# A change to a kernel

A Trainium2 kernel in Tile. Each change is traced through the code before it is run; then its result is given, and at the end why.

## The inputs

From the reference program:

~~~python
D_MODEL = 1024
BATCH = 1
SEQ = 512
DEPTH = 2
HEAD_DIM = 64
N_Q_HEADS = 8
N_KV_HEADS = 2
GQA_GROUP = N_Q_HEADS // N_KV_HEADS
WINDOW = 128
ROPE_THETA = 10000.0
RET_HEADS = 4
RET_QK_DIM = 128
RET_V_DIM = 2 * RET_QK_DIM
RET_CHUNK = 128
RET_THETA = 10000.0
D_FF = 4 * D_MODEL
EPS = 1e-6
ATT_Q = N_Q_HEADS * HEAD_DIM
ATT_KV = N_KV_HEADS * HEAD_DIM
RET_QK = RET_HEADS * RET_QK_DIM
RET_V = RET_HEADS * RET_V_DIM
SPLIT_SIZES = (ATT_Q, ATT_KV, ATT_KV, RET_QK, RET_QK, RET_V, RET_V, D_MODEL, D_MODEL)
W_IN = sum(SPLIT_SIZES)
SPLIT_POINTS = tuple(int(v) for v in np.cumsum(SPLIT_SIZES)[:-1])
kernel_name = "hybrid_swa_sink_retention_gated"
_drawn_inputs = setup_inputs
def setup_inputs(seed: int = 0) -> dict:
    key = jax.random.key(seed)
    ks = jax.random.split(key, 12)
    f32 = jnp.float32
    def nrm(k, shape, fan_in):
        return jax.random.normal(k, shape, f32) * (fan_in ** -0.5)
    return {
        "x": jax.random.normal(ks[0], (BATCH, SEQ, D_MODEL), f32),
        "g_mix": 1.0 + 0.05 * jax.random.normal(ks[1], (DEPTH, D_MODEL), f32),
        "w_in": nrm(ks[2], (DEPTH, D_MODEL, W_IN), D_MODEL),
        "sinks": 0.5 * jax.random.normal(ks[3], (DEPTH, N_Q_HEADS), f32),
        "w_a": nrm(ks[4], (DEPTH, ATT_Q, D_MODEL), ATT_Q),
        "w_b": nrm(ks[5], (DEPTH, RET_V, D_MODEL), RET_V),
        "w_out": nrm(ks[6], (DEPTH, D_MODEL, D_MODEL), D_MODEL),
        "g_mlp": 1.0 + 0.05 * jax.random.normal(ks[7], (DEPTH, D_MODEL), f32),
        "w_up": nrm(ks[8], (DEPTH, D_MODEL, D_FF), D_MODEL),
        "w_down": nrm(ks[9], (DEPTH, D_FF, D_MODEL), D_FF),
        "g_final": 1.0 + 0.05 * jax.random.normal(ks[10], (D_MODEL,), f32),
    }
def setup_inputs(seed=0):
    import zlib
    import numpy as np
    out = dict(_drawn_inputs(seed))
    spreads = {}
    factors = {'sinks': 7.584}
    for name, (base, spread) in spreads.items():
        noise = np.random.default_rng([zlib.crc32(name.encode()), seed]).standard_normal(out[name].shape)
        drawn = base * np.exp(spread * noise) if base else spread * noise
        out[name] = __import__('jax').numpy.asarray(drawn.astype(out[name].dtype))
    for name, factor in factors.items():
        out[name] = (out[name] * factor).astype(out[name].dtype)
    return out
~~~

## The kernel

This version passes the check below. Parts that the changes do not touch are left out, as marked.

~~~python
from contextlib import ExitStack
from functools import partial
import numpy as np
import concourse.bass as bass
import concourse.tile as tile
from concourse import mybir
from concourse._compat import with_exitstack
from concourse.masks import make_identity
F32 = mybir.dt.float32
F32R = mybir.dt.float32r
AF = mybir.ActivationFunctionType
ALU = mybir.AluOpType
AX = mybir.AxisListType
PSUM = bass.MemoryType.PSUM
P = 128
T = 512
D = 1024
KD = D // P
DEPTH = 2
NB = T // P
HEAD_DIM = 64
N_Q = 8
N_KV = 2
RET_HEADS = 4
RET_QK = 128
RET_V = 256
D_FF = 4096
EPS = 1e-6
MASKED = -3.0e38
O_Q = 0
O_K = O_Q + N_Q * HEAD_DIM
O_V = O_K + N_KV * HEAD_DIM
O_RQ = O_V + N_KV * HEAD_DIM
O_RK = O_RQ + RET_HEADS * RET_QK
O_RV = O_RK + RET_HEADS * RET_QK
O_RG = O_RV + RET_HEADS * RET_V
O_GA = O_RG + RET_HEADS * RET_V
O_GB = O_GA + D
N_IN = 46
UNIT = 1024
WARM = 10
PACE = 0.8
DEEP = 3
DELAY = 2
ASIDE = 48
FIRST_WIDE, LAST_WIDE = 6, 32
BETWEEN = (0, 2, 4, 5)
PARKED = (("w_b", 0), ("w_b", 2), ("w_out", 2), ("w_out", 4), ("w_out", 6))
H = T // 2
CROSSED = (0, 1, 4, 5, 2, 3, 6, 7)
def unit_order():
    def plain(name, *at):
        return [(name, i) for i in range(*at)]
    def pairs(src, *firsts):
        return [("pair", j, part, src) for j in firsts for part in range(4)]
    order = plain("w_in", 26) + plain("w_a", 4) + plain("w_in", 26, 46)
    order += pairs("w_b", 0, 2) + plain("w_b", 4, 8)
    order += plain("w_out", 2) + pairs("w_out", 2, 4, 6)
    for what, q, i in mlp_sequence():
        if what == "first":
            order += plain("w_up", 4)
        elif what == "pair":
            order += pairs("w_up", 8 * q + 2 * i)
        elif what == "down":
            order += plain("w_down", 8 * q + 2 * i, 8 * q + 2 * i + 2)
        else:
            order += plain("w_down", 8 * q, 8 * q + 8)
    return order
def mlp_sequence():
    seq = [("first", 0, 0), ("pair", 0, 2), ("pair", 0, 3)]
    for q in range(3):
        for i in range(4):
            seq += [("down", q, i), ("pair", q + 1, i)]
    return seq + [("last", 3, 0)]
def wide(chunk):
    return FIRST_WIDE <= chunk < LAST_WIDE
class Slots:
    def __init__(self, tiles):
        self.free = [[(t, i) for i in range(4)] for t in tiles]
    def one(self):
        part = [f for f in self.free if 0 < len(f) < 4]
        f = min(part, key=len) if part else next(f for f in self.free if f)
        return f.pop(0)
    def four(self):
        i = next(i for i, f in enumerate(self.free) if len(f) == 4)
        got, self.free[i] = self.free[i], []
        return got[0][0], got
    def give(self, *slots):
        for s in slots:
            own = [f for f in self.free if f and f[0][0] is s[0]]
            if own:
                own[0].append(s)
            else:
                next(f for f in self.free if not f).append(s)
def view(slot):
    return slot[0][:, slot[1], :]
@with_exitstack
def decoder(ctx, tc, xT, x_first, w_in, w_a, w_b, w_out, w_up, w_down, tables, decay, band, triangles, g_last, out):
    nc = tc.nc
    weights = {"w_in": w_in, "w_a": w_a, "w_b": w_b, "w_out": w_out, "w_up": w_up, "w_down": w_down}
    const = ctx.enter_context(tc.tile_pool(name="const", bufs=1))
    wpool = ctx.enter_context(tc.tile_pool(name="wpool", bufs=3))
    tmp = ctx.enter_context(tc.tile_pool(name="tmp", bufs=6))
    small = ctx.enter_context(tc.tile_pool(name="small", bufs=6))
    dram = ctx.enter_context(tc.tile_pool(name="dram", bufs=1, space=bass.MemoryType.DRAM))
    ps_mm = ctx.enter_context(tc.tile_pool(name="ps_mm", bufs=5, space=PSUM))
    ps_aux = ctx.enter_context(tc.tile_pool(name="ps_aux", bufs=3, space=PSUM))
    def f32(ap):
        return ap.bitcast(F32)
    def temp(name="t"):
        return tmp.tile([P, T], F32, tag="t", name=name)
    def big(name, dtype=F32):
        return tmp.tile([P, 2, T], dtype, tag="big", name=name, bufs=7)
    def bank(pool, name):
        return pool.tile([P, T], F32, tag=pool.name, name=name)
    n_gain, n_sink = 2 * DEPTH * KD, DEPTH * N_Q
    little_x = const.tile([P, P + KD * T], F32, name="x")
    gain = little_x[:, P - n_gain : P]
    sink = little_x[:, P - n_gain - n_sink : P - n_gain]
    eps, half, keep = (little_x[:, a : a + n] for a, n in ((0, 1), (8, N_KV), (16, P // 2)))
    keep = keep.bitcast(mybir.dt.uint8)
    x = little_x[:, P:].rearrange("p (k t) -> p k t", t=T)
    slots = Slots([const.tile([P, 4, T], F32R, name=f"r{i}") for i in range(14)])
    spill, aside = (dram.tile([P, KD, T], F32, name=n) for n in ("spill", "aside"))
    order = [(layer, *u) for layer in range(DEPTH) for u in unit_order()]
    raws, parts, homes = {}, {}, []
    state = {"next": 0, "loaded": 0, "split": 0}
    def halves(i):
        return (slice(0, UNIT // 2), slice(UNIT // 2, UNIT)) if i < 3 else (slice(0, UNIT),)
    last_low = []
    def raw_tile():
        return wpool.tile([P, UNIT], F32, tag="raw", name="raw")
    x_next = [1]
    def load_x():
        k = x_next[0]
        x_next[0] += 1
        nc.sync.dma_start(x[:, k, :], xT[:, k, :])
    def load_until(n):
        while state["loaded"] < min(n, len(order)):
            i = state["loaded"]
            layer, name, j = order[i][:3]
            if name == "pair":
                load_part(i)
            else:
                raws[i] = raw_tile()
                for at in halves(i):
                    queue = nc.scalar if i == 0 and at.start == 0 else nc.sync
                    queue.dma_start(raws[i][:, at], weights[name][layer, j][:, at])
                    if i < 3:
                        load_x()
            state["loaded"] += 1
    LEFT, RIGHT = slice(0, UNIT // 2), slice(UNIT // 2, UNIT)
    park = {at: dram.tile([P, 4, T], F32, name="park_%s_%d" % at) for at in PARKED}
    def is_parked(i):
        return order[i][1] == "pair" and (order[i][4], order[i][2]) in park
    def load_part(i):
        layer, _, j, part, src = order[i]
        one, two = (weights[src][layer, j + a] for a in range(2))
        if is_parked(i):
            sums = park[src, j]
            raws[i] = raw_tile()
            sides = ((one[:, LEFT], sums[:, 0, :]), (sums[:, 1, :], one[:, RIGHT]), (sums[:, 2, :], sums[:, 3, :]), (two[:, LEFT],))
            for side, part_of in zip((LEFT, RIGHT), sides[part]):
                nc.sync.dma_start(raws[i][:, side], part_of)
            return
        if part == 0:
            raws[i] = raw_tile()
            nc.sync.dma_start(raws[i][:, LEFT], one[:, LEFT])
            raws[i + 3] = raw_tile()
            nc.sync.dma_start(raws[i + 3], two)
        elif part == 1:
            raws[i] = big("raw2").rearrange("p a t -> p (a t)")
            nc.sync.dma_start(raws[i][:, RIGHT], one[:, RIGHT])
    def raws_ahead(layer, src, j):
        two = [big("ahead").rearrange("p a t -> p (a t)") for _ in range(2)]
        for b, w in enumerate(two):
            nc.sync.dma_start(w, weights[src][layer, j + b])
        return two
    def sums_ahead(src, j, two):
        w1, w2 = two
        s1 = temp("ahead1")
        nc.vector.tensor_tensor(s1, w2[:, RIGHT], w2[:, LEFT], ALU.add)
        nc.vector.tensor_tensor(w2[:, RIGHT], w1[:, LEFT], w2[:, RIGHT], ALU.subtract)
        nc.vector.tensor_tensor(w1[:, LEFT], s1, w1[:, LEFT], ALU.subtract)
        nc.vector.tensor_tensor(w1[:, RIGHT], w1[:, RIGHT], w1[:, LEFT], ALU.subtract)
        for n, part in enumerate((s1, w1[:, LEFT], w2[:, RIGHT], w1[:, RIGHT])):
            nc.sync.dma_start(park[src, j][:, n, :], part)
    def add_part(i):
        part = order[i][3]
        if part == 0:
            w2 = raws[i + 3]
            nc.vector.tensor_tensor(raws[i][:, RIGHT], w2[:, RIGHT], w2[:, LEFT], ALU.add)
        elif part == 1:
            w1 = raws[i - 1]
            nc.vector.tensor_tensor(raws[i][:, LEFT], w1[:, RIGHT], w1[:, LEFT], ALU.subtract)
        elif part == 2:
            raws[i] = big("raw3").rearrange("p a t -> p (a t)")
            w1, w2, z2 = raws[i - 2], raws[i + 1], raws[i - 1]
            nc.vector.tensor_tensor(raws[i][:, LEFT], w1[:, LEFT], w2[:, RIGHT], ALU.subtract)
            nc.vector.tensor_tensor(raws[i][:, RIGHT], z2[:, RIGHT], z2[:, LEFT], ALU.subtract)
    def split_until(n):
        while state["split"] < min(n, len(order)):
            i = state["split"]
            load_until(i + 3)
            paired = order[i][1] == "pair"
            if paired and not is_parked(i):
                add_part(i)
            raw = raws[i]
            if homes and i >= len(order) - len(homes):
                home = homes[len(order) - 1 - i]
                hi, lo = (home[:, 2 * a : 2 * a + 2, :].rearrange("p a t -> p (a t)") for a in range(2))
            else:
                first = (ASIDE, ASIDE) if paired else (0, 0)
                if paired and order[i][4] == "w_up" and wide(order[i][2]):
                    first = (ASIDE, 0)
                hi, lo = (
                    wpool.tile([P, UNIT + P], F32R, tag=n, name=n)[:, a : a + UNIT] for n, a in zip(("hi", "lo"), first)
                )
            for at in (LEFT,) if paired and order[i][3] == 3 else halves(i):
                if i == 0 and at.start == 0:
                    nc.vector.tensor_copy(hi[:, at], raw[:, at])
                else:
                    nc.scalar.activation(hi[:, at], raw[:, at], AF.Copy)
                last_low[:] = [nc.vector.tensor_tensor(lo[:, at], raw[:, at], f32(hi[:, at]), ALU.subtract).ins]
            raws.pop(i - 3 if paired and not is_parked(i) else i, None)
            parts[i] = (hi, lo)
            state["split"] += 1
    def unit(name, layer):
        i = state["next"]
        assert order[i][:2] == (layer, name), (order[i], layer, name)
        state["next"] += 1
        split_until(i + 3)
        return parts.pop(i)
    nc.sync.dma_start(little_x[:, P - n_gain - n_sink : P + T], x_first)
    load_until(3)
    load_x()
    ones = const.tile([P, P], F32R, name="ones")
    nc.vector.memset(f32(ones), 1.0)
    nc.scalar.activation(eps, f32(ones)[:, 0:1], AF.Sqrt)
    nc.scalar.activation(eps, f32(ones)[:, 0:1], AF.Copy, scale=EPS)
    warm = bank(ps_aux, "warm")
    for _ in range(WARM):
        nc.tensor.matmul(warm.rearrange("p (a b) -> p a b", b=P), ones, ones.unsqueeze(1).broadcast_to([P, 4, P]), start=True, stop=True)
    mask = const.tile([P, 2 * P], F32, name="mask")
    nc.sync.dma_start(mask, band)
    nc.sync.dma_start(keep, triangles)
    ident = const.tile([P, P], F32, name="ident")
    make_identity(nc, ident)
# ... lines 249 to 253 left out
    def products(ps, pairs, start, stop, resume=False):
        n = len(pairs)
        for i, ((ah, al), (bh, bl)) in enumerate(pairs):
            more = {"skip_group_check": True} if resume else {}
            nc.tensor.matmul(ps, ah, bh, start=start and i == 0, stop=False, **more)
            nc.tensor.matmul(ps, ah, bl, start=False, stop=False, **more)
            nc.tensor.matmul(ps, al, bh, start=False, stop=stop and i == n - 1, **more)
    def split(hi, lo, src, scale=None):
        if scale is None:
            nc.scalar.activation(hi, src, AF.Copy)
            nc.vector.tensor_tensor(lo, src, f32(hi), ALU.subtract)
        else:
            nc.scalar.activation(hi, src, AF.Copy, scale=scale)
            nc.vector.scalar_tensor_tensor(lo, src, scale, f32(hi), ALU.mult, ALU.subtract)
    xs, x_homes = [], []
    def new_input():
        x_homes[:] = [slots.four() for _ in range(KD // 2)]
        xs[:] = [(x_homes[k // 2][0][:, k % 2, :], x_homes[k // 2][0][:, 2 + k % 2, :]) for k in range(KD)]
    def old_input():
        for t in x_homes:
            slots.give(*t[1])
    background = []
    credit = [0.0]
    def advance(rate=1.0):
        credit[0] += rate
        while credit[0] >= 1.0:
            credit[0] -= 1.0
            while background:
                try:
                    next(background[0])
                    break
                except StopIteration:
                    background.pop(0)
    def drain():
        while background:
            advance()
    def chunk(name, layer, moving, evacuate, rate=1.0):
        hi, lo = unit(name, layer)
        n = len(moving)
        ps = bank(ps_mm, "mm")
        pairs = [((hi[:, k * P : (k + 1) * P], lo[:, k * P : (k + 1) * P]), moving[k]) for k in range(n)]
        advance(rate)
        products(ps, pairs[: n // 2], True, False)
        advance(rate)
        products(ps, pairs[n // 2 :], False, True)
        evacuate(ps)
    def group(name, layer, moving, evacuates, meanwhile=None):
        banks = [bank(ps_mm, "mm") for _ in range(4)]
        for u in range(4):
            hi, lo = unit(name, layer)
            for j in range(2):
                k = 2 * u + j
                for c, ps in enumerate(banks):
                    cols = slice(j * T + c * P, j * T + (c + 1) * P)
                    products(ps, [((hi[:, cols], lo[:, cols]), moving[k])], k == 0, k == KD - 1)
            if meanwhile and u in meanwhile:
                meanwhile[u]()
        return [partial(evacuate, ps) for ps, evacuate in zip(banks, evacuates)]
    def all_of(steps):
        for step in steps:
            step()
    def two_chunks(name, layer, moving, evacuates):
        banks = [bank(ps_mm, "mm") for _ in range(2)]
        for u in range(2):
            hi, lo = unit(name, layer)
            for j in range(4):
                k = 4 * u + j
                for c, ps in enumerate(banks):
                    cols = slice((2 * j + c) * P, (2 * j + c + 1) * P)
                    products(ps, [((hi[:, cols], lo[:, cols]), moving[k])], k == 0, k == KD - 1)
        for ps, evacuate in zip(banks, evacuates):
            evacuate(ps)
    def square_sum(acc, src, first):
        if first:
            nc.scalar.activation(acc, src, AF.Square)
        else:
            sq = temp("sq")
            nc.scalar.activation(sq, src, AF.Square)
            nc.vector.tensor_tensor(acc, acc, sq, ALU.add)
    def sum_parts(acc, folded=True):
        sh = tmp.tile([P, T], F32R, tag="sh", name="sh", bufs=1)
        if folded:
            upper, lower = slice(0, P // 2), slice(P // 2, P)
            rest = temp("rest")[upper, :]
            nc.scalar.activation(rest, acc[lower, :], AF.Copy)
            nc.vector.tensor_tensor(rest, rest, acc[upper, :], ALU.add)
            split(sh[upper, :], sh[lower, :], rest)
            return [sh]
        sl = tmp.tile([P, T], F32R, tag="sl", name="sl", bufs=1)
        split(sh, sl, acc)
        return [sh, sl]
    def inverse_rms_apart(both, n, dest):
        ps = bank(ps_aux, "ssq")
        for i, part in enumerate(both):
            nc.tensor.matmul(ps, ones, part, start=i == 0, stop=i == len(both) - 1)
        own = temp("own")[:, :P]
        for b in range(NB):
            rows, cols = slice(32 * b, 32 * b + 32), slice(b * P, (b + 1) * P)
            nc.scalar.activation(own[rows, :], ps[rows, cols], AF.Sqrt, bias=eps[rows, :], scale=1.0 / n)
        nc.vector.reciprocal(own, own)
        row = dram.tile([NB, P], F32, tag="row", name="row", bufs=2)
        nc.sync.dma_start(row, own[0 : P : P // NB, :])
        nc.sync.dma_start(dest, row.rearrange("b t -> (b t)").unsqueeze(0).broadcast_to([P, T]))
    def inverse_rms_halved(both, n, dest):
        ps = bank(ps_aux, "ssq")
        for i, part in enumerate(both):
            nc.tensor.matmul(ps, ones, part, start=i == 0, stop=i == len(both) - 1)
        own = temp("own")[:, : T // 2]
        sides = [(slice(a * P // 2, (a + 1) * P // 2), slice(a * T // 2, (a + 1) * T // 2)) for a in range(2)]
        for rows, cols in sides:
            nc.scalar.activation(own[rows, :], ps[rows, cols], AF.Sqrt, bias=eps[rows, :], scale=1.0 / n)
        nc.vector.reciprocal(own, own)
        for rows, cols in sides:
            for there, _ in sides:
                nc.scalar.activation(dest[there, cols], own[rows, :], AF.Copy)
    def inverse_rms(both, n, dest):
        ps = bank(ps_aux, "ssq")
        for i, part in enumerate(both):
            nc.tensor.matmul(ps, ones, part, start=i == 0, stop=i == len(both) - 1)
        nc.scalar.activation(dest, ps, AF.Sqrt, bias=eps, scale=1.0 / n)
        nc.vector.reciprocal(dest, dest)
    acc_of = {}
    def scaled_input(k, which):
        split(*xs[k], x[:, k, :], gain[:, which * KD + k : which * KD + k + 1])
    def squared_input(k, which):
        if k == 0:
            acc_of[which] = tmp.tile([P, T], F32, tag="acc", name="acc", bufs=1)
        square_sum(acc_of[which], x[:, k, :], k == 0)
    class Rms:
        def __init__(self, which, folded):
            self.which, self.folded = which, folded
        def prepare(self):
            self.parts = sum_parts(acc_of.pop(self.which), self.folded)
        def finish(self):
            self.value = tmp.tile([P, T], F32, tag="rstd", name="rstd", bufs=2)
            (inverse_rms if self.folded else inverse_rms_halved)(self.parts, D, self.value)
    def end(layer, uT):
        homes.extend(slots.four()[0] for _ in range(4))
# ... lines 392 to 396 left out
        sums = [small.tile([P, 8], F32, tag="st", name="st") for _ in range(NB)]
        def turned(f, b, at=slice(0, T)):
            pt = bank(ps_aux, "xT")[:, : at.stop - at.start]
            for i, c in enumerate(range(at.start // P, at.stop // P)):
                nc.tensor.transpose(pt[:, i * P : (i + 1) * P], x[:, 4 * f + c, b * P : (b + 1) * P], ident)
            return pt
        def multiply(ps, k, b, weights, start, stop, resume=False, at=slice(0, T)):
            hi, lo = weights
            cols, rows = slice((k % 2) * T + at.start, (k % 2) * T + at.stop), slice(b * P, (b + 1) * P)
            products(ps, [(tuple(m[:, rows] for m in uT[k]), (hi[:, cols], lo[:, cols]))], start, stop, resume)
# ... lines 407 to 416 left out
        H = T // 2
        steps = [(b, at) for b in range(NB) for at in ((slice(0, T),) if b < NB - 1 else (slice(0, H), slice(H, T)))]
        def seeded(b, at):
            ps = bank(ps_mm, "mm")[:, : at.stop - at.start]
            nc.scalar.activation(ps, turned(1, b, at), AF.Copy)
            return ps
        units = [unit("w_down", layer) for _ in range(4)]
        ahead = seeded(*steps[0])
        for b, ps in enumerate(banks):
            so_far = sums[b][:, 0:1]
# ... lines 427 to 430 left out
        for i, (b, at) in enumerate(steps):
            ps = ahead
            if i + 1 < len(steps):
                ahead = seeded(*steps[i + 1])
            for k in range(KD):
                multiply(ps, k, b, units[k // 2], False, False, True, at)
# ... lines 437 to 454 left out
    def layer_body(layer):
        g_mix, g_mlp = 2 * layer, 2 * layer + 1
        rms_mix, rms_mlp = Rms(g_mix, True), Rms(g_mlp, False)
        def rstd():
            return rms_mix.value
        def forms_home():
            t = slots.four()
            form = t[0].rearrange("p a (b t) -> p (a b) t", t=H).rearrange("p (j k s) t -> p j k s t", k=2, s=2)
            return t, form
# ... lines 464 to 467 left out
            def parts_of_forms(j):
                t = by_form[2 * (j // 2) + ks // 2]
                return [t[:, :, :, s, :] for s in range(2)]
# ... lines 471 to 476 left out
        def scaled_pair(ks, which):
            b = [big("xg") for _ in range(2)]
            for part, g in ((0, ks), (1, ks + 4)):
                for i in range(2):
                    col = which * KD + g + i
                    nc.scalar.activation(b[part][:, i, :], x[:, g + i, :], AF.Copy, scale=gain[:, col : col + 1])
            return b
        def form_of(by_form):
            return lambda j: [by_form[2 * (j // 2) + k // 2][:, j % 2, k % 2, :, :] for k in range(4)]
        def block(half, tokens):
            at = slice(tokens * H, tokens * H + H)
            return [x_homes[k // 2][0][:, k % 2 :: 2, at] for k in range(4 * half, 4 * half + 4)]
        FIRST, SECOND = slice(0, H), slice(H, T)
        def narrow_pair(pool, step, form, block, put):
            def multiply(ps, weights, left, moving, start=True):
                hi, lo = weights
                cols = [slice((0 if left else 4 * P) + k * P, (0 if left else 4 * P) + (k + 1) * P) for k in range(4)]
                pairs = [((hi[:, c], lo[:, c]), m if isinstance(m, tuple) else (m[:, 0, :], m[:, 1, :])) for c, m in zip(cols, moving)]
                products(ps, pairs, start, True, not start)
# ... lines 496 to 522 left out
        def scaled_tables(i):
            raw, t = big("rawtab"), big("tab")
            nc.sync.dma_start(raw, tables[:, 2 * i : 2 * i + 2, :])
            nc.vector.tensor_tensor(t, raw, rstd().unsqueeze(1).broadcast_to([P, 2, T]), ALU.mult)
            return [t[:, j, :] for j in range(2)]
        def rotate(ps, tabs, early=False):
            a, b = temp("rot"), temp("rot2")
            nc.scalar.activation(b[0:64, :], ps[64:128, :], AF.Copy)
            nc.scalar.activation(b[64:128, :], ps[0:64, :], AF.Copy)
            if early:
                nc.scalar.activation(a, ps, AF.Copy)
            nc.vector.tensor_tensor(a, a if early else ps, tabs[0], ALU.mult)
            nc.vector.tensor_tensor(b, b, tabs[1], ALU.mult)
            nc.vector.tensor_tensor(a, a, b, ALU.add)
            return a
# ... lines 538 to 545 left out
        rcol = small.tile([P, NB], F32, tag="rcol", name="rcol", bufs=2)
        def stats():
            rms_mix.finish()
            attn_tabs.extend(scaled_tables(0))
        def squares():
            for k in range(KD):
                squared_input(k, g_mix)
        def stats_first():
            rms_mix.prepare()
            stats()
        def rstd_columns():
            for b in range(NB):
                own = temp("sm")[:, :P]
                nc.vector.tensor_tensor_reduce(
                    own, rstd()[:, b * P : (b + 1) * P], ident, 1.0, 0.0, ALU.mult, ALU.add, rcol[:, b : b + 1]
                )
        def beside(g, stack, src):
            for s in range(2):
                own, other = 64 * s + 32 * g, 64 * s + 32 - 32 * g
                nc.sync.dma_start(f32(stack)[other : other + 32, :], f32(src)[own : own + 32, :])
        def put_k(ps):
            r = rotate(ps, attn_tabs, layer == 0)
            lo = big("klo")[:, 0, :]
            for g in range(N_KV):
                nc.scalar.activation(kh[g], r, AF.Copy)
            nc.vector.tensor_tensor(lo, r, f32(kh[0]), ALU.subtract)
            for g in range(N_KV):
                nc.vector.tensor_scalar(kl[g], lo, half[:, g : g + 1], None, ALU.mult)
                beside(g, kh[g], kh[g])
        def put_v(ps):
            r = big("v")[:, 0, :]
            if layer == 0:
                nc.scalar.activation(r, ps, AF.Copy)
            nc.vector.tensor_tensor(r, r if layer == 0 else ps, rstd(), ALU.mult)
            v_box.append(r)
        def turn_v():
            r = v_box.pop()
            pt = bank(ps_aux, "vT")
            for b in range(NB):
                nc.tensor.transpose(pt[:, b * P : (b + 1) * P], r[:, b * P : (b + 1) * P], ident)
            for g in range(N_KV):
                own, other = slice(64 * g, 64 * g + 64), slice(64 - 64 * g, 128 - 64 * g)
                src = pt.rearrange("p (b e) -> p b e", e=P)[:, :, own]
                both = v_both[g].rearrange("p (b e) -> p b e", e=P)
                high = v_high[g].rearrange("p (b e) -> p b e", e=P)
                split(both[:, :, own], both[:, :, other], src)
                nc.scalar.activation(high[:, :, own], src, AF.Copy)
        qlo = []
        def put_q(c):
            def put(ps):
                r = rotate(ps, attn_tabs, layer == 0 and c < 2)
                if c % 2 == 0:
                    qlo[:] = [big("qlo")]
                lo = qlo[0][:, c % 2, :]
                for g in range(N_KV):
                    nc.scalar.activation(q_s[g][:, c, :], r, AF.Copy)
                nc.vector.tensor_tensor(lo, r, f32(q_s[0][:, c, :]), ALU.subtract)
                for g in range(N_KV):
                    beside(g, q_s[g][:, c, :], lo)
            return put
# ... lines 606 to 617 left out
        def attention():
# ... lines 619 to 657 left out
            for n in range(NB):
# ... lines 659 to 661 left out
                for c in range(4):
# ... lines 663 to 682 left out
                    st = small.tile([P, 8], F32, tag="st", name="st")
# ... lines 684 to 726 left out
        def gate(dest):
            def put(ps):
                nc.vector.tensor_tensor(dest, ps, rstd(), ALU.mult)
                nc.scalar.activation(dest, dest, AF.Sigmoid)
            return put
        mixed = [x[:, c, :] for c in range(KD)]
        def put_gate(c):
            def put(ps):
                nc.vector.tensor_tensor(mixed[c], ps, rstd(), ALU.mult)
            return put
# ... lines 737 to 740 left out
        def put_ret(box, h):
            def put(ps):
                if not ret_tabs:
                    ret_tabs.extend(scaled_tables(1))
                hi, lo = slots.one(), slots.one()
                split(view(hi), view(lo), rotate(ps, ret_tabs))
                box[h] = (hi, lo)
            return put
        def qk(h, rate=1.0, between=lambda: None):
            chunk("w_in", layer, xs, put_ret(rk, h), rate)
            between()
            chunk("w_in", layer, xs, put_ret(rq, h), rate)
        rv = {}
        def values(pair, between=lambda: None):
            banks = [bank(ps_mm, "rv") for _ in range(NB)]
            for u in range(4):
                hi, lo = unit("w_in", layer)
                for j in range(2):
                    k = 2 * u + j
                    cols = slice(j * T, (j + 1) * T)
                    for b, ps in enumerate(banks):
                        at = slice(b * P, (b + 1) * P)
                        products(
                            ps, [(tuple(m[:, at] for m in xs[k]), (hi[:, cols], lo[:, cols]))], k == 0, k == KD - 1
                        )
                    advance()
                if u % 2 == 0:
                    between()
            for b, ps in enumerate(banks):
                hi, lo = slots.one(), slots.one()
                split(view(hi), view(lo), ps, rcol[:, b : b + 1])
                rv[pair, b] = (hi, lo)
        rg, rg_next, rg_tiles = {}, {}, {}
        def put_rg(i):
            def put(ps):
                if i % 2 == 0:
                    two = rg_tiles[i // 2] = big("z")
                    rg[i], rg_next[i + 1] = two[:, 0, :], two[:, 1, :]
                else:
                    rg[i] = rg_next.pop(i)
                nc.vector.tensor_tensor(rg[i], ps, rstd(), ALU.mult)
                if i >= 4:
                    silu(i)
            return put
        def silu(i):
            s = temp("sig")
            nc.scalar.activation(s, rg[i], AF.Sigmoid)
            nc.vector.tensor_tensor(rg[i], rg[i], s, ALU.mult)
        ret = {}
        def at(both, part, j):
            if j == NB - 1:
                return view(both[0][2])[:, T // 2 + part * P : T // 2 + (part + 1) * P]
            return view(both[part][j])[:, : T - j * P]
        class Head:
            def __init__(self, h):
                self.h = h
            def scores(self, js):
                h = self.h
                if js[0] == 0:
                    self.dm = tmp.tile([P, T], F32, tag="acc", name="dm", bufs=1)
                    nc.sync.dma_start(self.dm, decay[:, h, :])
                    self.s = [[slots.one() for _ in range(3)] for _ in range(2)]
                (qh_, ql_), (kh_, kl_) = ([view(s) for s in box[h]] for box in (rq, rk))
                for j in js:
                    n = T - j * P
                    ps = bank(ps_aux, "ret")
                    rows = slice(j * P, (j + 1) * P)
                    s = temp("s")
                    (tile_h, at_h), (tile_l, at_l) = rq[h]
                    if j == NB - 1 and tile_h is tile_l and at_l > at_h:
                        both = tile_h[:, at_h : at_l + 1 : at_l - at_h, j * P :]
                        nc.tensor.matmul(ps[:, : 2 * P], kh_[:, rows], both, start=True, stop=True)
                        nc.tensor.matmul(
                            ps[:, :P], kl_[:, rows], qh_[:, j * P :], start=False, stop=True, skip_group_check=True
                        )
                        nc.scalar.activation(s[:, :P], ps[:, P : 2 * P], AF.Copy)
                        nc.vector.tensor_tensor(s[:, :P], s[:, :P], ps[:, :P], ALU.add)
                        nc.vector.tensor_tensor(s[:, :P], s[:, :P], self.dm[:, :P], ALU.mult)
                    else:
                        pairs = [((kh_[:, rows], kl_[:, rows]), (qh_[:, j * P :], ql_[:, j * P :]))]
                        products(ps[:, :n], pairs, True, True)
                        nc.vector.tensor_tensor(s[:, :n], ps[:, :n], self.dm[:, :n], ALU.mult)
                    split(at(self.s, 0, j), at(self.s, 1, j), s[:, :n])
                if js[-1] == NB - 1:
                    slots.give(*rq.pop(h), *rk.pop(h))
                    self.rr, self.sq = [], []
            def outputs(self, e):
                h = self.h
                ps = bank(ps_aux, "r")
                cols = slice((h % 2) * RET_V + e * P, (h % 2) * RET_V + (e + 1) * P)
                for j in range(NB):
                    vhi, vlo = (view(s) for s in rv[h // 2, j])
                    parts = [at(self.s, part, j) for part in range(2)]
                    if j < NB - 1:
                        products(ps[:, j * P :], [((vhi[:, cols], vlo[:, cols]), parts)], j == 0, j == NB - 2)
                last = bank(ps_aux, "last")
                both = view(self.s[0][2])[:, T // 2 :]
                nc.tensor.matmul(last[:, : 2 * P], vhi[:, cols], both, start=True, stop=True)
                nc.tensor.matmul(last[:, :P], vlo[:, cols], both[:, :P], start=False, stop=True, skip_group_check=True)
                if e == 0:
                    self.both = big("rr")
                r = self.both[:, e, :]
                nc.scalar.activation(r, ps, AF.Copy)
                for a in range(2):
                    nc.vector.tensor_tensor(r[:, T - P :], r[:, T - P :], last[:, a * P : (a + 1) * P], ALU.add)
                q = temp("sq")
                nc.scalar.activation(q, r, AF.Square)
                self.rr.append(r)
                self.sq.append(q)
                if e == 1:
                    slots.give(*self.s[0], *self.s[1])
                    if h % 2:
                        for j in range(NB):
                            slots.give(*rv.pop((h // 2, j)))
                    nc.vector.tensor_tensor(q, self.sq[0], q, ALU.add)
                    self.parts = sum_parts(q)
            def norm(self):
                self.inv = temp("inv")
                (inverse_rms if self.h == 3 else inverse_rms_apart)(self.parts, RET_V, self.inv)
            def finish(self):
                h = self.h
                for e in range(2):
                    z = rg.pop(2 * h + e)
                    nc.vector.tensor_tensor(z, z, self.inv, ALU.mult)
                    nc.vector.tensor_tensor(z, self.rr[e], z, ALU.mult)
                    hi, lo = slots.one(), slots.one()
                    split(view(hi), view(lo), z)
                    ret[2 * h + e] = (hi, lo)
        def retention(pair):
            two = [Head(2 * pair), Head(2 * pair + 1)]
            for head in two:
                for js in ((0, 1), (2, 3)):
                    head.scores(js)
                    yield
            two[0].outputs(0)
            yield
            two[0].outputs(1)
            yield
            two[1].outputs(0)
            yield
            yield
            two[0].norm()
            yield
            two[1].outputs(1)
            yield
            yield
            yield
            two[1].norm()
            yield
            yield
            while 4 * pair + 3 not in rg:
                yield
            for head in two:
                head.finish()
                yield
            for i in (pair, pair + 2):
                homes_r[i] = forms_home()
                by_form_r[i] = homes_r[i][1]
            sum_input(by_form_r, [rg_tiles[2 * pair], rg_tiles[2 * pair + 1]], 2 * pair)
        homes_r, by_form_r = [None] * 4, [None] * 4
        qk(0, PACE)
        for i in range(4):
            chunk("w_in", layer, xs, put_rg(i), PACE)
        drain()
        rstd_columns()
        with tc.issue_after(last_exp[0]):
            for hs in (slice(0, T // 2), slice(T // 2, T)):
                nc.scalar.activation(x[:, :, hs], x[:, :, hs], AF.Sigmoid)
            for i in range(4):
                silu(i)
        to_load, to_sum = [(layer, *at) for at in PARKED], []
        def load_ahead():
            if to_load:
                to_sum.append((*to_load[0][1:], raws_ahead(*to_load.pop(0))))
        def ahead():
            if to_sum:
                with tc.issue_after(last_low[0]):
                    sums_ahead(*to_sum.pop(0))
            load_ahead()
        load_ahead()
        load_ahead()
        qk(1)
        values(0, ahead)
        aT = [(a_h[:, c, :], a_l[:, c, :]) for c in range(4)]
        for u in range(4):
            hi, lo = unit("w_a", layer)
            for j in range(2):
                c = 2 * u + j
                ps = bank(ps_mm, "mm")
                pairs = []
                for k in range(4):
                    cols = slice(k * 256 + j * P, k * 256 + (j + 1) * P)
                    pairs.append(((hi[:, cols], lo[:, cols]), aT[k]))
                products(ps, pairs, True, True)
                nc.vector.tensor_tensor(mixed[c], mixed[c], ps, ALU.mult)
            if u % 2 == 0:
                ahead()
        for t in a_t:
            slots.give(*t[1])
        background.append(retention(0))
        qk(2, between=ahead)
        qk(3)
        values(1)
        drain()
        background.append(retention(1))
        for i in range(4, 8):
            chunk("w_in", layer, xs, put_rg(i), 1.25)
        gates, gate_tiles, fresh = [], [], []
        def put_aside(c):
            def put(ps):
                if c % 2 == 0:
                    fresh[:] = [big("gb")]
                gate(fresh[0][:, c % 2, :])(ps)
                if c % 2:
                    nc.sync.dma_start(aside[:, c - 1 : c + 1, :], fresh[0])
            return put
        for c in range(KD):
            chunk("w_in", layer, xs, put_aside(c), 1.25)
        drain()
        old_input()
        def gate_tile():
            c = len(gates)
            two = big("gate")
            nc.sync.dma_start(two, aside[:, c : c + 2, :])
            gate_tiles.append(two)
            gates.extend(two[:, j, :] for j in range(2))
        ms = {}
        def split_mixed(c, m):
            hi, lo = slots.one(), slots.one()
            split(view(hi), view(lo), m)
            ms[CROSSED[c]] = (hi, lo)
        def put_mixed(c):
            def put(ps):
                m = gates[c]
                nc.vector.tensor_tensor(m, ps, m, ALU.mult)
                nc.vector.tensor_tensor(m, m, mixed[CROSSED[c]], ALU.add)
                split_mixed(c, m)
            return put
        rT = [tuple(view(s) for s in ret[k]) for k in range(KD)]
        delayed = []
        def delayed_step():
            turn = iter(range(6))
            def step(ins):
                now = next(turn)
                if now in (2, 4) and delayed:
                    with tc.issue_after(ins):
                        delayed.pop(0)()
            return step
        def mixed_pair(c):
            gate_tile()
            two, own = gate_tiles[c // 2], CROSSED[c]
            def put(i, at, src, z):
                return nc.vector.tensor_tensor(two[:, i, at], two[:, i, at], src, ALU.mult)
            narrow_pair(ps_aux if c == 0 else ps_mm, delayed_step(), form_of(by_form_r), block_r, put)
            nc.vector.tensor_tensor(two, two, x[:, own : own + 2, :], ALU.add)
            delayed.extend(partial(split_mixed, c + i, gates[c + i]) for i in range(2))
        def block_r(half, tokens):
            at = slice(tokens * H, tokens * H + H)
            return [tuple(m[:, at] for m in rT[CROSSED[k]]) for k in range(4 * half, 4 * half + 4)]
        for c in (0, 2):
            mixed_pair(c)
        all_of(delayed)
        delayed.clear()
        for t, _ in homes_r:
            slots.give(*t[1])
        homes_m = [forms_home(), None, forms_home(), None]
        by_form_m = [h and h[1] for h in homes_m]
        sum_input(by_form_m, gate_tiles[:2], 0)
        for c in range(4, KD):
            if c % 2 == 0:
                gate_tile()
            chunk("w_b", layer, rT, put_mixed(c))
        for k in range(KD):
            slots.give(*ret.pop(k))
        homes_m[1::2] = [forms_home() for _ in range(2)]
        by_form_m[:] = [h[1] for h in homes_m]
        sum_input(by_form_m, gate_tiles[2:], 2)
        source = xT if layer == 0 else spill
        for c in range(KD):
            nc.sync.dma_start(x[:, c, :], source[:, c, :])
        new_input()
        def next_input(c):
            scaled_input(c, g_mlp)
            squared_input(c, g_mlp)
        def put_x(c):
            def put(ps):
                nc.vector.tensor_tensor(x[:, c, :], x[:, c, :], ps, ALU.add)
                delayed.append(partial(next_input, c))
            return put
        def add_to_x(c):
            def put(i, at, src, z):
                own = x[:, c + i, at] if isinstance(i, int) else x[:, c : c + 2, at]
                return nc.vector.tensor_tensor(own, own, src, ALU.add)
            return put
        mT = [tuple(view(s) for s in ms[k]) for k in range(KD)]
        def block_m(half, tokens):
            at = slice(tokens * H, tokens * H + H)
            return [tuple(m[:, at] for m in mT[k]) for k in range(4 * half, 4 * half + 4)]
        two_chunks("w_out", layer, [mT[k] for k in CROSSED], [put_x(c) for c in range(2)])
        for c in range(2, KD, 2):
            pool = ps_mm if c == 4 else ps_aux
            narrow_pair(pool, delayed_step(), form_of(by_form_m), block_m, add_to_x(c))
            delayed.extend(partial(next_input, c + i) for i in range(2))
        all_of(delayed)
        for k in range(KD):
            slots.give(*ms.pop(k))
        for t, _ in homes_m:
            slots.give(*t[1])
        def positive(i, at, src, z):
            factor = rms_mlp.value[:, at]
            if not isinstance(i, int):
                factor = factor.unsqueeze(1).broadcast_to([P, 2, H])
            return nc.vector.scalar_tensor_tensor(z[:, i, at], src, 0.0, factor, ALU.max, ALU.mult)
        homes_x = [forms_home() for _ in range(4)]
        by_form = [h[1] for h in homes_x]
        form = form_of(by_form)
        up = [[] for _ in range(4)]
        up_slots = [[] for _ in range(4)]
        def put_up(ps):
            t = temp("up")
            nc.vector.scalar_tensor_tensor(t, ps, 0.0, rms_mlp.value, ALU.max, ALU.mult)
            nc.scalar.activation(t, t, AF.Square)
            hi, lo = slots.one(), slots.one()
            split(view(hi), view(lo), t)
            up[0].append((view(hi), view(lo)))
            up_slots[0].extend((hi, lo))
        def up_home():
            if any(len(f) == 4 for f in slots.free):
                t, own = slots.four()
                return t[:, 0:2, :], t[:, 2:4, :], own
            return big("uhi", F32R), big("ulo", F32R), []
        def wide_pair(first, close, pool, step):
            def multiply(ps, weights, left, moving, start=True):
                hi, lo = weights
                more = {} if start else {"skip_group_check": True}
                both = ps.rearrange("p (s t) -> p s t", t=H)
                for k, m in enumerate(moving):
                    c = slice((0 if left else 4 * P) + k * P, (0 if left else 4 * P) + (k + 1) * P)
                    nc.tensor.matmul(both, hi[:, c], m, start=start and k == 0, stop=False, **more)
                    nc.tensor.matmul(ps[:, :H], lo[:, c], m[:, 0, :], start=False, stop=k == 3 and start, **more)
            def join(dest, ps):
                side = temp("side")[:, :H]
                nc.scalar.activation(side, ps[:, H:], AF.Copy)
                nc.vector.tensor_tensor(dest, ps[:, :H], side, ALU.add)
            def join_copied(dest, ps, u):
                nc.vector.tensor_tensor(u[:, :H], u[:, :H], u[:, H:], ALU.add)
                nc.vector.tensor_tensor(u[:, :H], u[:, :H], ps[:, H:], ALU.add)
                nc.vector.tensor_tensor(dest, ps[:, :H], u[:, :H], ALU.add)
            b, a, e = (bank(pool, "mm") for _ in range(3))
            eu, bu, z = temp("eu"), temp("bu"), big("z")
            part = unit("pair", layer)
            multiply(a, part, True, block(0, 0))
            if first:
                nc.tensor.matmul(b, part[0][:, :P], xs[0][0], start=True, stop=True)
            ins = nc.vector.tensor_copy(b, a).ins if close else nc.scalar.activation(b, a, AF.Copy).ins
            step(ins)
            multiply(e, part, False, form(0))
            ins = nc.scalar.activation(eu, e, AF.Copy).ins
            step(ins)
            part = unit("pair", layer)
            multiply(b, part, True, form(1), False)
            ins = nc.scalar.activation(bu, b, AF.Copy).ins
            step(ins)
            multiply(a, part, False, block(1, 0), False)
            join(z[:, 0, :H], a)
            step(ins)
            part = unit("pair", layer)
            multiply(b, part, True, form(2), False)
            join_copied(z[:, 1, H:], b, eu)
            step(ins)
            multiply(e, part, False, block(1, 1), False)
            join_copied(z[:, 0, H:], e, bu)
            step(ins)
            part = unit("pair", layer)
            multiply(b, part, True, form(3), False)
            for half in (1, 0):
                at = slice(half * H, half * H + H)
                if half == 0:
                    join(z[:, 1, at], b)
                factor = rms_mlp.value[:, at].unsqueeze(1).broadcast_to([P, 2, H])
                nc.vector.scalar_tensor_tensor(z[:, :, at], z[:, :, at], 0.0, factor, ALU.max, ALU.mult)
            return z
        def pair(q, i, late):
            c = 8 * q + 2 * i
            pool = ps_aux if i % 2 == 0 else ps_mm
            turn = iter(range(7))
            def step(ins):
                now = next(turn)
                while late and now == BETWEEN[4 - len(late)]:
                    with tc.issue_after(ins), tc.issue_after(last_low[0]):
                        late.pop(0)()
            z = wide_pair(c == FIRST_WIDE + 2, i == 0 and q > 1, pool, step) if wide(c) else narrow_pair(pool, step, form, block, positive)
            all_of(late)
            late.clear()
            hi, lo, own = up_home()
            for i in range(2):
                nc.scalar.activation(z[:, i, :], z[:, i, :], AF.Square)
                split(hi[:, i, :], lo[:, i, :], z[:, i, :])
                up[q].append((hi[:, i, :], lo[:, i, :]))
            up_slots[q].extend(own)
        def put_down(c, last=False):
            def put(ps):
                nc.vector.tensor_tensor(x[:, c, :], x[:, c, :], ps, ALU.add)
                if last:
                    scaled_input(c, g_mix + 2)
                    squared_input(c, g_mix + 2)
                    nc.sync.dma_start(spill[:, c, :], x[:, c, :])
            return put
        def first_hooks():
            def at1():
                rms_mlp.finish()
                sum_input(by_form, scaled_pair(2, g_mlp), 2)
            return {0: lambda: (rms_mlp.prepare(), sum_input(by_form, scaled_pair(0, g_mlp), 0)), 1: at1}
        for what, q, i in mlp_sequence():
            if what == "first":
                late = group("w_up", layer, xs, [put_up] * 4, first_hooks())
            elif what == "pair":
                pair(q, i, late)
# ... lines 1159 to 1185 left out
def _by_chunk(w, cols):
    return w[:, cols].reshape(-1, P, len(cols)).transpose(1, 0, 2)
def _units_group(w, cols):
    t = _by_chunk(w, cols)
    return [t[:, 2 * u : 2 * u + 2].reshape(P, UNIT) for u in range(4)]
def _units_twos(w):
    units = []
    for i in range(0, w.shape[1], 2 * P):
        t = _by_chunk(w, np.arange(i, i + 2 * P))
        units += [t[:, 4 * u : 4 * u + 4].reshape(P, UNIT) for u in range(2)]
    return units
def _units_chunks(w, cols):
    n = UNIT // (w.shape[0] // P)
    return [_by_chunk(w, cols[i : i + n]).reshape(P, UNIT) for i in range(0, len(cols), n)]
def _w_in_units(w):
# ... lines 1201 to 1207 left out
    def pairs(o, h):
        return np.concatenate([o + h * RET_QK + 2 * r(64) + s for s in range(2)])
    def qk(h):
        return _units_chunks(w, pairs(O_RK, h)) + _units_chunks(w, pairs(O_RQ, h))
    units = _units_group(w, np.concatenate([head_k, head_v, heads_q[0], heads_q[1]]))
    units += _units_chunks(w, heads_q[2]) + _units_chunks(w, heads_q[3])
    units += _units_chunks(w, O_GA + r(D))
    units += qk(0)
    units += _units_chunks(w, O_RG + r(T))
    units += qk(1)
    units += _units_group(w, O_RV + r(T))
    units += qk(2) + qk(3)
    units += _units_group(w, O_RV + T + r(T))
    units += _units_chunks(w, O_RG + T + r(T))
    units += _units_chunks(w, O_GB + _crossed(r(D)))
    return units
def _crossed(cols):
    return cols.reshape(KD, P)[list(CROSSED)].reshape(-1)
def _swapped(u):
    return np.concatenate([u[:, UNIT // 2 :], u[:, : UNIT // 2]], 1)
def _out_units(w):
    r = np.arange
    units = _units_twos(w[_crossed(r(D))][:, : 2 * P])
    return units + [_swapped(u) if i % 2 else u for i, u in enumerate(_units_chunks(w, 2 * P + r(D - 2 * P)))]
def _ret_units(w):
    cols = _crossed(np.arange(D))
    paired = _units_chunks(w[cols], cols[:T])
    return [_swapped(u) if i % 2 else u for i, u in enumerate(paired)] + _units_chunks(w, cols[T:])
def _up_units(w):
    units = _units_group(w, np.arange(T))
    for i, u in enumerate(_units_chunks(w, np.arange(T, D_FF))):
        units.append(np.concatenate([u[:, UNIT // 2 :], u[:, : UNIT // 2]], 1) if i % 2 else u)
    return units
def _down_units(w, last):
    units = []
    for q in range(4):
        rows = w[q * D : (q + 1) * D]
        if q < 3:
            units += _units_twos(rows)
        elif last:
            units += _units_group(rows, np.arange(T)) + _units_group(rows, T + np.arange(T))
        else:
            units += _half_grouped(rows)
    return units
def _half_grouped(w):
    r = np.arange
    return _units_group(w, r(T)) + _units_chunks(w, T + r(T))
def _stack(w, of):
    return np.ascontiguousarray(np.stack([np.stack(of(m)) for m in w]))
def _tables():
# ... lines 1258 to 1260 left out
    ang = pos[None, :] * np.tile(inv, 4)[:, None]
# ... lines 1262 to 1264 left out
    ang_r = pos[None, :] * np.tile(theta, 2)[:, None]
# ... lines 1266 to 1272 left out
    before = np.arange(P)[None, :] < np.arange(P)[:, None]
    triangles = np.concatenate([before, ~before], 1).astype(np.uint8)
    return rotary, decay, band, triangles
def _laid_out(x, g_mix, w_in, sinks, w_a, w_b, w_out, g_mlp, w_up, w_down, g_final):
    r = np.arange
    wa_rows = np.concatenate([(4 * g + c) * HEAD_DIM + r(HEAD_DIM) for c in range(4) for g in range(2)])
# ... lines 1279 to 1284 left out
    return {
# ... lines 1286 to 1288 left out
        "w_a": _stack(w_a, lambda w: _units_chunks(w[wa_rows], r(D))),
        "w_b": _stack(w_b, _ret_units),
        "w_out": _stack(w_out, _out_units),
        "w_up": _stack(w_up, _up_units),
        "w_down": np.ascontiguousarray(np.stack([np.stack(_down_units(m, l == DEPTH - 1)) for l, m in enumerate(w_down)])),
        "tables": rotary,
# ... lines 1295 to 1299 left out
def kernel(**inputs):
# ... lines 1301 to 1304 left out
    args = {
        n: nc.dram_tensor(f"{n}_in", a.shape, mybir.dt.from_np(a.dtype), kind="ExternalInput").ap()
        for n, a in arrays.items()
    }
    out = nc.dram_tensor("y_out", (T, D), F32, kind="ExternalOutput").ap()
# ... lines 1310 to 1315 left out
~~~

## The check

Each version is built for the chip and then run in the instruction-level simulator with its race detector on. The run must end, and the outputs must be finite and agree with the reference within bounds. A version can fail by a data race, a semaphore race, a deadlock, NaN or inf, wrong values, a read of memory that it has not written, or a refusal by the build. The simulator fills memory that was never written with NaN and refuses most reads of bytes that still belong to an earlier tile. Tile gives a tile its slot at its first write; tiles of one tag take their slots in the order in which the code first writes them, while other ready work may be reordered; a deadlock over slots is found when the kernel is built.

## Change 1, to the kernel above

~~~diff
--- before.py
+++ after.py
@@ -45,7 +45,7 @@
 ASIDE = 48
 FIRST_WIDE, LAST_WIDE = 6, 32
 BETWEEN = (0, 2, 4, 5)
-PARKED = (("w_b", 0), ("w_b", 2), ("w_out", 2), ("w_out", 4), ("w_out", 6))
+PARKED = (("w_b", 0), ("w_b", 2), ("w_out", 2), ("w_out", 4), ("w_out", 6), ("w_up", 4))
 H = T // 2
 CROSSED = (0, 1, 4, 5, 2, 3, 6, 7)
 def unit_order():
@@ -939,7 +939,7 @@
             slots.give(*t[1])
         background.append(retention(0))
         qk(2, between=ahead)
-        qk(3)
+        qk(3, between=ahead)
         values(1)
         drain()
         background.append(retention(1))
~~~

### Trace

1. Hunks.
 - Hunk 1 adds `("w_up", 4)` to `PARKED`. It touches `park` (one more DRAM tile `[P, 4, T]`), `is_parked`, `load_part`, `split_until`, `to_load`, and the "raw" and "big" tags around that pair.
 - Hunk 2 makes `qk(3)` call `ahead` between its two chunks. It touches "big", "t", the vector queue and the sync DMA queue.

2. Does the key name a real pair? `mlp_sequence` begins with `("first",0,0), ("pair",0,2)`, so `pairs("w_up", 8*0+2*2)` gives j = 4. `order[i][4], order[i][2]` is then `("w_up", 4)`, and all four parts are parked. `wide(4)` is False since 6 <= 4 fails, so the pair goes to `narrow_pair`, the consumer that the parked `w_b` and `w_out` pairs use.

3. Is every parked pair summed? `to_load` now has 6 entries per layer. Two `load_ahead()` calls come first. Calls of `ahead`: `values(0, ahead)` at u = 0, 2; the `w_a` loop at u = 0, 2; `qk(2)`; `qk(3)`. That is 6. Call 1 sums pair 1 and loads 3; call 4 sums 4 and loads 6; call 5 sums 5; call 6 sums `("w_up", 4)`. Without hunk 2 the sixth would stay unwritten; hunk 2 closes that. The first `load_part` read of it comes after all of `w_out`'s units, well past `qk(3)`. Layer 1's rewrite comes after layer 0's reads in program order, and Tile tracks both on the DRAM tile.

4. Are layout and sums the same? `_up_units` puts chunk 4 at unit 4 (enumerate i = 0, plain) and chunk 5 at unit 5 (i = 1, swapped). `raws_ahead` reads units 4 and 5. On the `add_part` route, part 0 is (w1L, w2R+w2L), part 1 is (s1-w1L, w1R), part 2 is (w1L-w2R, w1R-(s1-w1L)), and part 3 is w2L.
 `sums_ahead` stores s1, s1-w1L, w1L-w2R and w1R-(s1-w1L) as 0, 1, 3rd-written index 2, and 3. In it `w2[:, RIGHT]` is overwritten with w1L-w2R before `w1[:, LEFT]` changes, and s1 was taken earlier. `sides` gives the same four parts with the same operations in the same order. Values match.

5. Is the new neighbour, parked pair followed at once by an unparked pair (chunk 6), handled? Call the parts P0..P3, N0..N3. For N0..N2 `raws.pop(i - 3, None)` hits keys P1..P3, already popped, and the default takes it. N3 pops N0. `add_part` at N2 reads `raws[i-2]`, `raws[i+1]`, `raws[i-1]` = N0, N3, N1, all present.

6. Can the three "raw" slots lock? Splitting unit i loads i+2. At split P2, N0 and N3 are loaded: the order is P2, P3, N0, N3. N0 takes P1's slot, and N3 waits for P2's, whose split reads only P2, loaded already. N1 is a "big". The first `w_down` raw, loaded at split N2, takes P3's slot; the next takes N0's after the N2 addition. No wait points forward.

7. Does "big" (7 slots) hold through the longer prefetch? During `values(0)` and `w_a`: `ret_tabs` 1, `rg_tiles[0..1]` 2, two prefetched pairs 4, total 7. After call 4 it is now still 7, where the older list left 5. Pair 6's load waits for pair 4's stores, which are emitted before it. After call 5: 5. `retention(0)` steps 1-4 run in `qk(2)`; step 5, in `qk(3)`'s first chunk, takes `rr`: 6. Call 6 sums the last pair. Step 7 takes the second `rr`: at worst 1+2+2+2 = 7. Fits, and the prefetched pair is released by stores that depend only on emitted work. Later `load_part` and `add_part` no longer take "raw2" and "raw3" for chunk 4, so pressure there falls.

8. Does `s1` (tag "t", 6 slots) collide in call 6? Head 0's two `sq` temps were consumed by `sum_parts` in step 6, and `inv` comes only at step 9. No long-lived temp is held. `issue_after(last_low[0])` points to a split already emitted, whose raw load precedes on the sync queue; its hi/lo slots need only earlier matmuls.

9. Do the late evacuations in `pair(0, 2)` lock with `last_low`? They free four `ps_mm` banks while this pair uses `ps_aux`. At now 0 the last low is P2's, needing the slots of the group's last unit, whose matmuls are already issued. At 4 and 5 the last low is N0's, needing P1's matmuls, into `ps_aux`. `narrow_pair`'s body is partly left out, but its weight order is unchanged.

10. Legality: all new accesses are SBUF vector operations and SBUF/DRAM copies of 512 fp32 per partition. There is no accumulate or cast, which the Trainium skill's page "DMA: Bandwidth & Descriptors" would confine to GpSimd. SBUF does not grow; DRAM grows by 1 MiB.

11. Weighing: no fault found. The riskiest new access is `load_part`'s read of `park["w_up", 4]`; it is closed by `qk(3, between=ahead)`, the sixth call. The tightest resource is "big" at exactly 7, with no forward wait. The forecast is a pass.

Verdict before the run: it passes the check (chance of passing: 89 in 100).

### Result

The version passed the check.

## Why change 1 passed

A near version deadlocked:

~~~text
DeadlockException: Deadlock detected!
Tile dm_2396 (needed by I-2397, InstDMACopy from kernel.py::801) is waiting for a slot of tag 'acc' of pool 'tmp' (bufs=1); all of that tag's slots are held by dm_2325.
Tile rr_1970 (needed by I-1971, InstActivation from kernel.py::843) is waiting for a slot of tag 'big' of pool 'tmp' (bufs=7); all of that tag's slots are held by ahead_1749, ahead_1750, ahead_1871, ahead_1872, tab_1090, z_1241, z_1323.
Tile last_1998 (needed by I-1999, InstMatmult from kernel.py::838) is waiting for a slot of tag 'ps_aux' of pool 'ps_aux' (bufs=3); all of that tag's slots are held by last_1967, r_1957, r_1988.
[cut]
~~~

From that version to this one:

~~~diff
--- before.py
+++ after.py
@@ -46,5 +46,5 @@
 FIRST_WIDE, LAST_WIDE = 6, 32
 BETWEEN = (0, 2, 4, 5)
-PARKED = (("w_b", 0), ("w_b", 2), ("w_out", 2), ("w_out", 4), ("w_out", 6), ("w_up", 4), ("w_up", 6))
+PARKED = (("w_b", 0), ("w_b", 2), ("w_out", 2), ("w_out", 4), ("w_out", 6), ("w_up", 4))
 H = T // 2
 CROSSED = (0, 1, 4, 5, 2, 3, 6, 7)
@@ -941,5 +941,5 @@
         qk(2, between=ahead)
         qk(3, between=ahead)
-        values(1, ahead)
+        values(1)
         drain()
         background.append(retention(1))
~~~

The easiest break is "big" (7 slots) when `retention(0)` first runs `self.both = big("rr")`, in the first chunk of `qk(3)`. The rotary table takes 1 slot and `rg_tiles` 2, so only four more fit. With six `PARKED` entries, call 4 of `ahead` loads the last pair and call 5, in `qk(2)`, finds `if to_load:` empty. One prefetched pair remains: 1+2+2 = 5, and `rr` makes 6.

In the near version the seventh entry made call 5 load another pair. The message lists exactly that: `ahead_1749`, `ahead_1750`, `ahead_1871`, `ahead_1872`, `tab_1090`, `z_1241`, `z_1323`, with `rr_1970` waiting. The next sums that free a pair are in call 6, emitted after head 0's outputs. Likely they cannot run ahead: their `temp("ahead1")` follows `temp("sq")` in tag "t", and that square reads `rr`. The waits of `last_1998` and `dm_2396` are likely downstream. The rule, that tiles of one tag get slots in first-write order, is from the stated checker rules. The second hunk's extra calls come later than the block; here `qk(3, between=ahead)` already sums the sixth pair.

On a chip. No chip run of this version is shown, and a pass in the simulator leaves that open.

The trace in hindsight. Step 7 decided it: its 7, 5, 6 recount correctly, and step 3's six calls put the last load before call 5. The near version's message confirms the "big" limit. It did not state that a seventh entry would overfill the tag before call 6.
Step 10 is false: "SBUF/DRAM copies of 512 fp32 per partition". `raws_ahead` copies whole units, UNIT = 1024 fp32 per partition; only stores and parked half-loads are 512. The outcome is unaffected.
Step 9 rested on `narrow_pair`, partly left out; the pass settles that no deadlock arises there.

To carry over. When a prefetch list sharing a rotating tag grows, count the tag's live tiles at each later allocation emitted before the call that frees the oldest prefetched pair, including waits through other tags' first-write order.
